# Second-gate broadcast sum moved into the down projection as split F32R matmuls, with keep-busy matmuls before the up projection and a small retiming of attention and column-sum steps

A Trainium2 kernel in raw Bass, reviewed for correctness before it was run.

## The reference

~~~python
import jax, jax.numpy as jnp
from jax import lax
import numpy as np
D_MODEL = 2048
BATCH = 1
SEQ = 256
DEPTH = 1
ATTN_HEADS = 8
ATTN_HEAD_DIM = 128
ATTN_WIDTH = ATTN_HEADS * ATTN_HEAD_DIM
DILATED_PATTERNS = ((128, 1), (512, 4), (2048, 16))
Q_BLOCK = 128
ROPE_THETA = 500000.0
ROT_DIM = ATTN_HEAD_DIM // 4
HGRN_HEADS = 8
HGRN_EXPAND = 128
HGRN_HEAD_V = 128
HGRN_KEY_WIDTH = HGRN_HEADS * HGRN_EXPAND
HGRN_VAL_WIDTH = HGRN_HEADS * HGRN_HEAD_V
HGRN_CHUNK = 64
MIX_WIDTH = ATTN_WIDTH + HGRN_VAL_WIDTH
IN_WIDTH = 3 * ATTN_WIDTH + 2 * HGRN_KEY_WIDTH + 2 * HGRN_VAL_WIDTH
D_FF = 5632
CONV_WIDTH = 3
N_MOD = 6
EPS = 1e-6
kernel_name = "hybrid_dilated_swa_hgrn2_convffn_adaln"
def rms_norm(x, w):
    xf = x.astype(jnp.float32)
    y = xf * lax.rsqrt(jnp.mean(xf * xf, axis=-1, keepdims=True) + EPS)
    return y.astype(x.dtype) * w
def partial_rotary(x, positions):
    inv_freq = 1.0 / (ROPE_THETA ** (jnp.arange(0, ROT_DIM, 2, dtype=jnp.float32) / ROT_DIM))
    ang = positions.astype(jnp.float32)[..., None] * inv_freq
    cos = jnp.cos(ang)[:, :, None, :]
    sin = jnp.sin(ang)[:, :, None, :]
    xf = x[..., :ROT_DIM].astype(jnp.float32)
    x1, x2 = xf[..., : ROT_DIM // 2], xf[..., ROT_DIM // 2:]
    rot = jnp.concatenate([x1 * cos - x2 * sin, x2 * cos + x1 * sin], axis=-1).astype(x.dtype)
    return jnp.concatenate([rot, x[..., ROT_DIM:]], axis=-1)
def dilated_window_attention(q, k, v):
    B, S, H, Dh = q.shape
    nblk = S // Q_BLOCK
    scale = Dh ** -0.5
    qb = q.reshape(B, nblk, Q_BLOCK, H, Dh).transpose(1, 0, 2, 3, 4)
    def one_block(args):
        blk, q_blk = args
        t = blk * Q_BLOCK + jnp.arange(Q_BLOCK, dtype=jnp.int32)
        outs, lses = [], []
        for (w, d) in DILATED_PATTERNS:
            j = jnp.arange(w // d + 1, dtype=jnp.int32)
            idx = t[:, None] - d * j[None, :]
            valid = idx >= 0
            idxc = jnp.maximum(idx, 0)
            kg = jnp.take(k, idxc, axis=1)
            vg = jnp.take(v, idxc, axis=1)
            s = jnp.einsum('bqhd,bqjhd->bhqj', q_blk, kg).astype(jnp.float32) * scale
            s = jnp.where(valid[None, None], s, -jnp.inf)
            lse = jax.nn.logsumexp(s, axis=-1)
            p = jnp.exp(s - lse[..., None])
            outs.append(jnp.einsum('bhqj,bqjhd->bqhd', p.astype(v.dtype), vg).astype(jnp.float32))
            lses.append(lse)
        wmix = jax.nn.softmax(jnp.stack(lses, axis=0), axis=0)
        wmix = wmix.transpose(0, 1, 3, 2)[..., None]
        return jnp.sum(wmix * jnp.stack(outs, axis=0), axis=0).astype(q.dtype)
    o = lax.map(one_block, (jnp.arange(nblk, dtype=jnp.int32), qb))
    return o.transpose(1, 0, 2, 3, 4).reshape(B, S, H * Dh)
def hgrn2(q, f_logit, i, g, lb, gnorm_w):
    B, S, _ = q.shape
    H, K, V, C = HGRN_HEADS, HGRN_EXPAND, HGRN_HEAD_V, HGRN_CHUNK
    n = S // C
    f = lb + (1.0 - lb) * jax.nn.sigmoid(f_logit.astype(jnp.float32))
    log_f = jnp.log(f)
    kk = 1.0 - f
    qf = jax.nn.silu(q.astype(jnp.float32)) * (K ** -0.5)
    vf = i.astype(jnp.float32)
    def to_chunks(a, dim):
        return a.reshape(B, n, C, H, dim).transpose(1, 0, 3, 2, 4)
    qc, kc, lc, vc = to_chunks(qf, K), to_chunks(kk, K), to_chunks(log_f, K), to_chunks(vf, V)
    causal = jnp.tril(jnp.ones((C, C), dtype=bool))[:, :, None]
    def step(state, inp):
        q_c, k_c, l_c, v_c = inp
        b = jnp.cumsum(l_c, axis=2)
        decay = jnp.exp(jnp.where(causal, b[:, :, :, None, :] - b[:, :, None, :, :], -jnp.inf))
        a = jnp.einsum('bhtk,bhsk,bhtsk->bhts', q_c, k_c, decay)
        o = (jnp.einsum('bhtk,bhkv->bhtv', q_c * jnp.exp(b), state)
             + jnp.einsum('bhts,bhsv->bhtv', a, v_c))
        b_last = b[:, :, -1:, :]
        new_state = (jnp.exp(b_last[:, :, 0, :])[..., None] * state
                     + jnp.einsum('bhsk,bhsv->bhkv', k_c * jnp.exp(b_last - b), v_c))
        return new_state, o
    s0 = jnp.zeros((B, H, K, V), jnp.float32)
    _, o = lax.scan(step, s0, (qc, kc, lc, vc))
    o = o.transpose(1, 0, 3, 2, 4).reshape(B, S, H, V)
    o = o * lax.rsqrt(jnp.mean(o * o, axis=-1, keepdims=True) + EPS) * gnorm_w.astype(jnp.float32)
    o = o * jax.nn.silu(g.astype(jnp.float32)).reshape(B, S, H, V)
    return o.reshape(B, S, H * V).astype(q.dtype)
def causal_depthwise_conv(u, w, b):
    S = u.shape[1]
    kw = w.shape[0]
    up = jnp.pad(u, ((0, 0), (kw - 1, 0), (0, 0)))
    return sum(up[:, j:j + S] * w[j] for j in range(kw)) + b
def setup_inputs(seed: int = 0) -> dict:
    key = jax.random.key(seed)
    ks = jax.random.split(key, 16)
    f32 = jnp.float32
    nrm = lambda k, shape, s: jax.random.normal(k, shape, f32) * s
    x = jax.random.normal(ks[0], (BATCH, SEQ, D_MODEL), f32)
    c = jax.random.normal(ks[1], (BATCH, D_MODEL), f32)
    offset = jax.random.randint(ks[2], (BATCH, 1), 0, 1024, dtype=jnp.int32)
    positions = offset + jnp.arange(SEQ, dtype=jnp.int32)[None, :]
    return {
        "x": x,
        "c": c,
        "positions": positions,
        "w_ada": nrm(ks[3], (DEPTH, D_MODEL, N_MOD * D_MODEL), 0.5 * D_MODEL ** -0.5),
        "b_ada": nrm(ks[4], (DEPTH, N_MOD * D_MODEL), 0.01),
        "norm1_w": 1.0 + nrm(ks[5], (DEPTH, D_MODEL), 0.02),
        "w_in": nrm(ks[6], (DEPTH, D_MODEL, IN_WIDTH), D_MODEL ** -0.5),
        "lb_logits": nrm(ks[7], (DEPTH + 1, HGRN_KEY_WIDTH), 0.5),
        "gnorm_w": 1.0 + nrm(ks[8], (DEPTH, HGRN_HEAD_V), 0.02),
        "w_out": nrm(ks[9], (DEPTH, MIX_WIDTH, D_MODEL), MIX_WIDTH ** -0.5),
        "norm2_w": 1.0 + nrm(ks[10], (DEPTH, D_MODEL), 0.02),
        "w_up": nrm(ks[11], (DEPTH, D_MODEL, 2 * D_FF), D_MODEL ** -0.5),
        "conv_w": nrm(ks[12], (DEPTH, CONV_WIDTH, 2 * D_FF), CONV_WIDTH ** -0.5),
        "conv_b": nrm(ks[13], (DEPTH, 2 * D_FF), 0.01),
        "w_down": nrm(ks[14], (DEPTH, D_FF, D_MODEL), D_FF ** -0.5),
        "final_norm_w": 1.0 + nrm(ks[15], (D_MODEL,), 0.02),
    }
def reference(x, c, positions, w_ada, b_ada, norm1_w, w_in, lb_logits, gnorm_w, w_out,
              norm2_w, w_up, conv_w, conv_b, w_down, final_norm_w):
    B, S, _ = x.shape
    lb_all = jnp.cumsum(jax.nn.softmax(lb_logits.astype(jnp.float32), axis=0), axis=0)
    c_act = jax.nn.silu(c)
    for l in range(DEPTH):
        mod = c_act @ w_ada[l] + b_ada[l]
        sh1, sc1, g1, sh2, sc2, g2 = [m[:, None, :] for m in jnp.split(mod, N_MOD, axis=-1)]
        h = rms_norm(x, norm1_w[l]) * (1.0 + sc1) + sh1
        proj = h @ w_in[l]
        o0 = 0
        aq = proj[..., o0:o0 + ATTN_WIDTH]; o0 += ATTN_WIDTH
        ak = proj[..., o0:o0 + ATTN_WIDTH]; o0 += ATTN_WIDTH
        av = proj[..., o0:o0 + ATTN_WIDTH]; o0 += ATTN_WIDTH
        hq = proj[..., o0:o0 + HGRN_KEY_WIDTH]; o0 += HGRN_KEY_WIDTH
        hf = proj[..., o0:o0 + HGRN_KEY_WIDTH]; o0 += HGRN_KEY_WIDTH
        hi = proj[..., o0:o0 + HGRN_VAL_WIDTH]; o0 += HGRN_VAL_WIDTH
        hg = proj[..., o0:o0 + HGRN_VAL_WIDTH]
        qa = partial_rotary(aq.reshape(B, S, ATTN_HEADS, ATTN_HEAD_DIM), positions)
        ka = partial_rotary(ak.reshape(B, S, ATTN_HEADS, ATTN_HEAD_DIM), positions)
        va = av.reshape(B, S, ATTN_HEADS, ATTN_HEAD_DIM)
        y_attn = dilated_window_attention(qa, ka, va)
        y_rec = hgrn2(hq, hf, hi, hg, lb_all[l], gnorm_w[l])
        y_mix = jnp.concatenate([y_attn, y_rec], axis=-1) @ w_out[l]
        x = x + g1 * y_mix
        h = rms_norm(x, norm2_w[l]) * (1.0 + sc2) + sh2
        u = causal_depthwise_conv(h @ w_up[l], conv_w[l], conv_b[l])
        gate, up = u[..., :D_FF], u[..., D_FF:]
        x = x + g2 * ((jax.nn.silu(gate) * up) @ w_down[l])
    return rms_norm(x, final_norm_w)
_drawn_inputs = setup_inputs
def setup_inputs(seed=0):
    import zlib
    import numpy as np
    out = dict(_drawn_inputs(seed))
    spreads = {}
    factors = {'b_ada': 5.189,
     'norm1_w': 8.0,
     'lb_logits': 7.013,
     'gnorm_w': 8.0,
     'norm2_w': 8.0,
     'conv_b': 39.506,
     'final_norm_w': 7.547}
    for name, (base, spread) in spreads.items():
        noise = np.random.default_rng([zlib.crc32(name.encode()), seed]).standard_normal(out[name].shape)
        drawn = base * np.exp(spread * noise) if base else spread * noise
        out[name] = __import__('jax').numpy.asarray(drawn.astype(out[name].dtype))
    for name, factor in factors.items():
        out[name] = (out[name] * factor).astype(out[name].dtype)
    return out
~~~

## The kernel before

This version passed the check below.

Parts that the change does not touch are left out, as marked.

~~~python
from contextlib import ExitStack
import numpy as np
import concourse.bass as bass
from concourse import mybir
F32 = mybir.dt.float32
F32R = mybir.dt.float32r
U8 = mybir.dt.uint8
I32 = mybir.dt.int32
ALU = mybir.AluOpType
ACT = mybir.ActivationFunctionType
AX = mybir.AxisListType
P = 128
SEQ, D, FF = 256, 2048, 5632
KT = D // P
TB = SEQ // P
HEADS, DH = 8, 128
ROT = DH // 4
LEVELS = 8
NF = FF // P
EPS = 1e-6
SCALE = DH ** -0.5
UW = 512
UK = 2
RING = 4
AHEAD = RING
AW = D // 2
HQ, HF, HG, AQ, AK = 0, 8, 16, 24, 32
SH1, SC1, G1, SH2, SC2, G2 = range(6)
GROUPS = (("hq", 0), ("hf", 0), ("hi", 0), ("hq", 1), ("hf", 1), ("hi", 1), ("aq", 0), ("ak", 0), ("av", 0),
          ("aq", 1), ("ak", 1), ("av", 1), ("hg", 0), ("hg", 1))
COLUMN = {"aq": 0, "ak": 1024, "av": 2048, "hq": 3072, "hf": 4096, "hi": 5120, "hg": 6144}
SLOT = {"aq": AQ, "ak": AK, "hq": HQ, "hf": HF}
NG = len(GROUPS)
GROUP = {key: n for n, key in enumerate(GROUPS)}
PROJ_UNITS = NG * 8
EARLY = 3
CHUNKS, CT = 4, 4
PER_CHUNK = 2 * EARLY
EARLY_UNITS = CHUNKS * PER_CHUNK
BANK = [(2, 0, 4)[n] if n < EARLY else n % 2 * 2 for n in range(NG)]
def unit_of(u):
    if u < EARLY_UNITS:
        return u % PER_CHUNK // 2, u // PER_CHUNK * 2 + u % 2
    return u // 8, u % 8
EVAC_AT = [EARLY_UNITS - PER_CHUNK + 2 * n + 1 if n < EARLY else 8 * n + 7 for n in range(NG)]
PC_RING = 12
PE_TILES = ((2, 5, 8, 11), (1, 5, 9, 13), (1, 5, 9, 13), (1, 5, 9, 13))
PC_OF_PE = [c * KT + r for c in range(CHUNKS) for r in PE_TILES[c]]
PC_OF_DVE = [i for i in range(CHUNKS * KT) if i not in PC_OF_PE]
OUT0, UP0 = PROJ_UNITS, PROJ_UNITS + 32
HGRN_AT = [8 * (3 + hd) for hd in range(HEADS)]
ATT_AT = (72, 81, 90, 91, 98, 99, 106, 107)
ATT_S = (7, 7, 5, 7, 5, 7, 5, 7)
ATT_O = (7, 7, 4, 6, 4, 6, 4, 6)
ATT_BUF = (0, 0, 1, 0, 1, 0, 1, 0)
ROPE_OF = (("aq", 0), ("ak", 0), ("aq", 1), ("ak", 1))
ROPES = tuple(8 * GROUP[key] + 8 for key in ROPE_OF)
OUT_PAIRS = (0, 1, 2, 4, 5, 3, 6, 7)
HALVES = ((SH2, 0), (G1, 1), (G1, 0), (SH2, 1), (SC2, 0), (SC2, 1))
COLUMN_HALVES = (0, 3, 4, 5)
def piece_steps():
    at = [EARLY_UNITS - 4 + k for k in range(4)]
    for n in range(3, 9):
        at += [8 * n + k for k in (1, 3, 4, 5, 6, 7)]
    for n in range(9, 11):
        at += [8 * n + k for k in (1, 3, 4, 6, 7)]
    for n in range(11, 14):
        at += [8 * n + k for k in (0, 1, 2, 3, 4, 5, 6)]
    return at + [OUT0 + k for k in range(25)]
PIECE_AT = piece_steps()
assert len(PIECE_AT) == 96
OUT_AT = (OUT0 + 8, OUT0 + 16, OUT0 + 24)
SUM_AT = (PIECE_AT[15] + 3, PIECE_AT[31] + 5, 95, 108, 127, 140)
SUM_BANK = (7, 7, 6, 6, 4, 7)
GATE_OF = (2, 3, 0, 1)
GATE_AT = (PIECE_AT[31] + 3, PIECE_AT[31] + 5, 95, 95)
GATE_BANK = (7, 7, 4, 6)
FINAL_DVE = ((0, slice(0, 768)), (0, slice(768, 1536)), (0, slice(1536, D)), (1, slice(0, 768)), (1, slice(1536, D)))
FINAL_ACT = ((1, slice(768, 1536)),)
class Phase:
    def __init__(self, kind, groups, units, ada, last):
        self.kind, self.groups, self.units, self.ada = kind, groups, units, ada
        self.tiles = 4 if kind == "channel" else 2
        self.unit0, self.tile0, self.pe0, self.ada0, self.chan0 = last
        self.pe_per = units - 1 + self.tiles
    def next(self, ada):
        n = self.groups
        return (self.unit0 + n * self.units, self.tile0 + n * self.tiles, self.pe0 + n * self.pe_per,
# ... lines 89 to 94 left out
UP = Phase("channel", 22, 8, 0, (UP0, 8, UP0, len(PIECE_AT), 0))
DOWN = Phase("token", 4, 22, 0, UP.next(32))
ADA_PAIRS = 8
# ... lines 98 to 115 left out
def constants():
# ... lines 117 to 122 left out
    freq = np.tile(np.concatenate([-inv, inv]), P // ROT)[:, None]
# ... lines 124 to 127 left out
def build(nc, x, c, positions, w_ada, b_ada, norm1_w, w_in, lb_logits, gnorm_w, w_out,
# ... lines 129 to 132 left out
    x1_dram = nc.dram_tensor("x1_spill", (P, TB, D), F32, kind="Internal").ap()
    with ExitStack() as ctx:
        def at(off, name, shape, dt=F32):
            return nc.alloc_sbuf_tensor_at(name, [P] + shape, dt, offset=BASE + off)
        def sem(name):
            return ctx.enter_context(nc.semaphore(name))
        BASE = 16512
        K = 1024
# ... lines 141 to 149 left out
        Z = 96 * K
# ... lines 151 to 176 left out
        mlo_h = at(Z, "mlo_h", [HEADS, SEQ], F32R)
        mhi_a = at(Z + 24 * K, "mhi_a", [HEADS, SEQ], F32R)
        mlo_a = at(Z + 32 * K, "mlo_a", [HEADS, SEQ], F32R)
        g1b = at(Z + 56 * K, "g1b", [AW])
        x1 = at(Z + 40 * K, "x1", [TB, D])
        ytmp = at(Z + 69 * K, "ytmp", [UW])
        htmp = at(Z + 64 * K, "htmp", [2, SEQ])
        diag = at(Z + 66 * K, "diag", [TB, P])
        x1T = at(Z + 72 * K, "x1T", [KT, SEQ])
        x1sq = at(Z + 88 * K + 512, "x1sq", [UW])
        act_hi = at(Z, "act_hi", [NF, SEQ], F32R)
        act_lo = at(Z + 44 * K, "act_lo", [NF, SEQ], F32R)
        gate = at(Z + 88 * K, "gate", [4, SEQ])
        up = at(Z + 92 * K, "up", [4, SEQ])
        acc_g2 = at(Z + 96 * K, "acc_g2", [D])
        junk2 = at(Z + 88 * K, "junk2", [UW])
        xsq = at(Z + 96 * K, "xsq", [UW])
        Q = Z + 104 * K
        ident = at(Q, "ident", [P])
        ones = at(Q + 512, "ones", [P])
        evt = at(Z + 111 * K + 864 - 4 * K, "evt", [4, SEQ])
        lvl = at(Z + 111 * K + 864 - 4 * K, "lvl", [LEVELS, P])
        g1b_later = at(Z + 111 * K + 864 - 4 * K, "g1b_later", [AW])
        NPRM = 65 + 4 * 88
        prm = at(Q + K, "prm", [NPRM])
        small = at(Q + K + 4 * NPRM + 28, "small", [256])
        assert Q + K + 4 * NPRM + 28 + 256 * 4 <= Z + 107 * K + 864 and BASE + Z + 111 * K + 864 <= 229368
        g1q = [g1b[:, 0:UW], g1b[:, UW:], g1b_later[:, 0:UW], g1b_later[:, UW:]]
        lnm, freq = tab[:, 0:3 * P], tab[:, 3 * P:3 * P + 1]
        qp, ks = qk[:, :, 0], qk[:, :, 1]
        n1w, n2w, lbl = prm[:, 16:32], prm[:, 32:48], prm[:, 48:64]
# ... lines 208 to 226 left out
        bank = ctx.enter_context(nc.psum_tensor("bank", [P, 8, 512], F32))
# ... lines 228 to 238 left out
        s_pcp = sem("s_pcp")
        s_pcd = sem("s_pcd")
        s_diag0 = sem("s_diag0")
        s_gate = sem("s_gate")
        s_a = [sem(f"s_a{j}") for j in range(RING)]
        s_hi = sem("s_hi")
        s_lo = sem("s_lo")
        s_ada = sem("s_ada")
        s_pe = sem("s_pe")
        s_ev = sem("s_ev")
        s_evt = sem("s_evt")
        s_evac = sem("s_evac")
        s_acch = [sem("s_acch0"), sem("s_acch1")]
        s_accg = sem("s_accg")
        s_red = sem("s_red")
        s_redc = sem("s_redc")
        s_col = sem("s_col")
        s_colr = sem("s_colr")
        s_g1 = sem("s_g1")
        s_v = sem("s_v")
        s_s = sem("s_s")
        s_p = sem("s_p")
        s_prmT = sem("s_prmT")
        s_prm = sem("s_prm")
        s_csilu = sem("s_csilu")
        s_lbd = sem("s_lbd")
        s_lbe = sem("s_lbe")
        s_lb = sem("s_lb")
        s_ms = sem("s_ms")
        s_rt = sem("s_rt")
        s_xT = sem("s_xT")
# ... lines 270 to 342 left out
        def _(sp):
# ... lines 344 to 356 left out
            def load_piece(p):
                mod, half = HALVES[p // 16]
                row = p % 16 * P
                if p < RING:
                    sp.wait_ge(s_h, KT)
                sp.wait_ge(s_ada, p + 1)
                sp.dma_start(araw[:, p % RING],
                             w_ada[row:row + P, mod * D + half * AW:mod * D + (half + 1) * AW]).then_inc(s_a[p % RING], 16)
# ... lines 365 to 400 left out
            def load_ada(number, slot, mod, row, half):
                sp.wait_ge(s_ada, number + 1)
                src = w_ada[bass.ds(row, P), mod * D + half * AW:mod * D + (half + 1) * AW]
                sp.dma_start(araw[:, slot], src).then_inc(s_a[slot], 16)
# ... lines 405 to 426 left out
        def _(gp):
            st = Steps(gp, s_p)
            gp.memset(ones[:], 1.0).then_inc(s_cst, 1)
            gp.memset(epsc, EPS).then_inc(s_cst, 1)
            def init_acc(a, mod, done):
# ... lines 432 to 495 left out
        def _(act):
# ... lines 497 to 504 left out
            def hi_part(slot, count, ready=None):
                act.wait_ge(s_w[slot], count)
                if ready is not None:
                    act.wait_ge(s_pe, ready)
                act.activation(whi[:, slot], wraw[:, slot], ACT.Copy).then_inc(s_hi, 1)
            def hi_ahead(ph, unit0, i, j, pe0, loads):
                hi_part((unit0 + j) % RING, i * loads + ((unit0 + j) // RING + 1) * 16, slot_free(ph, pe0, j))
# ... lines 512 to 521 left out
            for k in range(KT // 2):
                act.wait_ge(s_xT, k + 1)
                act.activation(xT[:, 2 * k:2 * k + 2, :], ps[2 + k % 4][:, :].rearrange("p (a t) -> p a t", a=2),
                               ACT.Copy).then_inc(s_xTc, 1)
            def first_hi(v):
                hi_part(v % RING, (v // RING + 1) * 16, v - RING + 1 if v >= RING else None)
# ... lines 528 to 544 left out
            def evacuate(n):
                name, g = GROUPS[n]
                act.wait_ge(s_pe, EVAC_AT[n] + 1)
                for q in range(2):
                    src = ps[BANK[n] + q]
                    if name in ("hi", "av"):
                        col = (name == "av") * HEADS * DH + g * UW
                        act.activation(vtok[:, q, col:col + UW], src, ACT.Copy).then_inc(s_ev, 1)
                    elif name == "hg":
                        act.activation(gtok[:, q, g * UW:(g + 1) * UW], src, ACT.Silu).then_inc(s_ev, 1)
                    else:
                        first = SLOT[name] + 4 * g + 2 * q
                        func = {"hq": ACT.Silu, "hf": ACT.Sigmoid, "aq": ACT.Copy, "ak": ACT.Copy}[name]
                        act.activation(proj[:, first:first + 2, :], src.rearrange("p (a t) -> p a t", a=2), func).then_inc(s_ev, 1)
            def x1_squares(g, b):
                act.wait_ge(s_x1, 2 * g + b + 1)
                if g or b:
                    act.wait_ge(s_x1sq, 2 * g + b)
                act.activation(x1sq[:], x1[:, b, g * UW:(g + 1) * UW], ACT.Square, accum_out=ssg[:, b, g:g + 1]).then_inc(s_x1sq, 1)
            def x1_columns(g):
                for q in range(2):
                    act.wait_ge(s_x1T, 2 * g + q + 1)
                    act.activation(x1T[:, 4 * g + 2 * q:4 * g + 2 * q + 2, :],
                                   ps[4 + 2 * (g % 2) + q].rearrange("p (a t) -> p a t", a=2), ACT.Copy).then_inc(s_x1Tc, 1)
            for s in range(PER_CHUNK * (CHUNKS - 1), UP0):
                v = s + AHEAD
# ... lines 571 to 579 left out
                for hd in range(HEADS):
# ... lines 581 to 590 left out
                    if s == s0:
# ... lines 592 to 594 left out
                        act.activation(ks[:, 0].rearrange("p (n c) -> p n c", c=2), decays(0), ACT.Identity,
                                       bias=ones[:, 0:1], scale=-1.0).then_inc(s_ks, 1)
                    elif s == s0 + 9:
                        act.wait_ge(s_mB, hd + 1)
                        for b in range(TB):
                            for r0, w, col in ((0, 32, 0), (64, 32, 0), (0, 64, 1)):
                                src = ps[5][r0:r0 + w, (2 * col + b) * P + r0 + w:(2 * col + b) * P + r0 + 2 * w]
                                act.activation(amat[r0:r0 + w, b * P + r0 + w:b * P + r0 + 2 * w], src, ACT.Copy).then_inc(s_mC, 1)
                        act.wait_ge(s_cross, hd + 1)
                        act.activation(amat[:, 2 * P:], ps[6][:, 0:P], ACT.Copy).then_inc(s_crossC, 1)
                    elif s == s0 + 11:
                        act.wait_ge(s_o, hd + 1)
# ... lines 607 to 610 left out
                        act.wait_ge(s_scA, hd + 1)
                        act.activation(proj[:, HQ + hd, :], ps[6][:, 0:SEQ], ACT.Copy).then_inc(s_oc, 1)
                if s == HGRN_AT[HEADS - 1] + 17:
                    st.wait()
                    act.activation(ord_, oss, ACT.Sqrt, bias=epsq, scale=1.0 / DH).then_inc(s_ort, 1)
                for a in range(HEADS):
# ... lines 617 to 626 left out
                    elif s == s0 + 4:
                        act.wait_ge(s_rden, a + 1)
                        act.activation(prob[buf][:, 0:P], prob[buf][:, 0:P], ACT.Copy, scale=rden[buf][:, 0:1]).then_inc(s_pn, 1)
                        act.activation(prob[buf][:, P:], prob[buf][:, P:], ACT.Copy, scale=rden[buf][:, 1:2]).then_inc(s_pn, 1)
                    elif s == s0 + 6:
                        act.wait_ge(s_pT, a + 1)
                        if before:
                            act.wait_ge(s_ao, before[-1] + 1)
                        act.activation(probT[buf][:], ps[ATT_S[a]][:, 0:3 * P], ACT.Copy).then_inc(s_pTc, 1)
                    elif s == s0 + 8:
                        act.wait_ge(s_ao, a + 1)
                        act.activation(mhi_a[:, a, :], ps[ATT_O[a]][:, 0:SEQ], ACT.Copy).then_inc(s_amh, 1)
                for e in range(4):
                    if s == GATE_AT[e] + 1:
                        act.wait_ge(s_gate, e + 1)
                        act.activation(g1q[GATE_OF[e]], ps[GATE_BANK[e]], ACT.Copy).then_inc(s_g1, 1)
                for half, at_, banks in ((0, 107, (0, 1)), (1, 115, (5, 7))):
                    if s == at_:
# ... lines 645 to 671 left out
            def ffn_half(i, half, finished, first=0):
                pe0 = (i * 2 + half) * ph.pe_per + ph.pe0
                banks = bank[:, 4 - 4 * half:8 - 4 * half, 256:512]
                for j in range(AHEAD + first, 8 + AHEAD):
                    hi_ahead(ph, ph.unit0 + half * 8, i, j, pe0, 64)
                    if j == AHEAD and finished:
                        if half:
                            act.wait_ge(s_convu, i + 1)
                        else:
                            act.wait_ge(s_convg, i)
                        act.activation(evt[:], banks, ACT.Copy).then_inc(s_evt, 1)
                    if j == AHEAD + 5:
                        if half:
                            act.wait_ge(s_convg, i + 1)
                            act.activation(gate[:], gate[:], ACT.Silu).then_inc(s_silu, 1)
                        elif finished:
                            act.wait_ge(s_prod, i)
                            act.activation(act_hi[:, bass.ds(i * 4 - 4, 4), :], up[:], ACT.Copy).then_inc(s_acthi, 1)
            ffn_half(0, 0, False, 4)
            ffn_half(0, 1, True)
            with act.Fori(1, ph.groups // 2) as i:
                ffn_half(i, 0, True)
                ffn_half(i, 1, True)
            def final_squares(g):
                if g == 0:
                    act.wait_ge(s_red, CHUNKS + 1)
                for b in range(TB):
                    final_square(g, b)
            def final_square(g, b):
                act.wait_ge(s_xg, 2 * g + b + 1)
                if g or b:
                    act.wait_ge(s_xsq, 2 * g + b)
                act.activation(xsq[:], xr[:, b, g * UW:(g + 1) * UW], ACT.Square, accum_out=ssf[:, b, g:g + 1]).then_inc(s_xsq, 1)
            ph = DOWN
            for g in range(ph.groups):
                for j in range(AHEAD, ph.units + AHEAD):
                    if g == 0 and j == AHEAD:
                        act.wait_ge(s_convg, 11)
                        act.activation(evt[:], bank[:, 4:8, 256:512], ACT.Copy).then_inc(s_evt, 1)
                    unit = ph.unit0 + g * ph.units + j
                    if unit < ph.unit0 + ph.groups * ph.units:
                        hi_part(unit % RING, (unit // RING + 1) * 16, slot_free(ph, ph.pe0 + g * ph.pe_per, j))
                    if g == 0 and j == AHEAD + 5:
                        act.wait_ge(s_prod, 11)
                        act.activation(act_hi[:, NF - 4:, :], up[:], ACT.Copy).then_inc(s_acthi, 1)
                    if g and j == AHEAD + 2:
                        final_squares(g - 1)
# ... lines 719 to 725 left out
            for n, (b, cols) in enumerate(FINAL_ACT):
                act.activation(xr[:, b, cols], xr[:, b, cols], ACT.Copy, scale=ss[:, b:b + 1]).then_inc(s_fina, 1)
                act.wait_ge(s_fina, n + 1)
                act.dma_start(out_tok[:, b, cols], xr[:, b, cols]).then_inc(s_out, 16)
        @block.tensor
        def _(pe):
# ... lines 732 to 746 left out
            def chunk_columns(c):
                pe.wait_ge(s_pcd, sum(i < (c + 1) * KT for i in PC_OF_DVE))
                for k in range(2 * CT):
                    last = pe.matmul(ps[6 + c % 2][:, k:k + 1], acc_c[:, c % 2, k * P:(k + 1) * P], ones[:, 0:1],
                                     start=False, stop=True, skip_group_check=True)
                last.then_inc(s_red, 1)
            pe.wait_ge(s_csilu, 1)
            first_piece(2)
# ... lines 755 to 826 left out
            def hgrn_out(hd):
# ... lines 828 to 833 left out
                pe.matmul(ps[6][:, P:SEQ], amat[:, 2 * P:], vtok[:, 0, cols], start=True, stop=False)
                pe.matmul(ps[6][:, P:SEQ], amat[:, P:2 * P], vtok[:, 1, cols], start=False, stop=True).then_inc(s_o, 1)
            def hgrn_transposes(half, banks):
                pe.wait_ge(s_y, 8 * half + 8)
# ... lines 838 to 879 left out
            def column_sums(hh):
                pe.wait_ge(s_ada, 16 * (hh + 1) + 4)
                if hh == 3:
                    pe.wait_ge(s_amix, 6)
                elif hh > 3:
                    pe.wait_ge(s_x1Tc, 2 * hh - 6)
                for k in range(8):
                    col = hh % 2 * AW + k * P
                    last = pe.matmul(col2[hh][:, k:k + 1], acc[:, col:col + P], ones[:, 0:1], start=True, stop=True)
                last.then_inc(s_col, 1)
            def gate_rows(e):
                pe.wait_ge(s_ada, 16 * (e // 2 + 2) + 4)
                if e == 0:
                    pe.wait_ge(s_colr, 1)
                elif e == 1:
                    pe.wait_ge(s_g1, 1)
                elif e == 2:
                    pe.wait_ge(s_mB, HEADS)
                    pe.wait_ge(s_mC, 6 * HEADS)
                else:
                    pe.wait_ge(s_oc, HEADS)
                col = GATE_OF[e] * UW
                pe.matmul(ps[GATE_BANK[e]], ones[:], acc[:, col:col + UW], start=True, stop=True).then_inc(s_gate, 1)
            def x1_transposes(g):
                if g < 2:
                    pe.wait_ge(s_amix, HEADS)
                    pe.wait_ge(s_hmix, 4)
                else:
                    pe.wait_ge(s_x1Tc, 2 * g - 2)
                    pe.wait_ge(s_colr, 1 + g)
                for b in range(TB):
                    pe.wait_ge(s_x1, 2 * g + b + 1)
                    for k in range(4):
                        col = k % 2 * SEQ + b * P
                        ins = pe.transpose(ps[4 + 2 * (g % 2) + k // 2][:, col:col + P],
                                           x1[:, b, (4 * g + k) * P:(4 * g + k + 1) * P], ident[:])
                        if b and k % 2:
                            ins.then_inc(s_x1T, 1)
            def after(s):
                for g in range(3):
                    if s == OUT_AT[g] + 3:
                        x1_transposes(g)
                for hd in range(HEADS):
                    if s == HGRN_AT[hd] + 3:
                        scores_a(hd)
                    elif s == HGRN_AT[hd] + 7:
                        scores_b(hd)
# ... lines 927 to 968 left out
            for g in range(4):
                for j in range(8):
                    u = OUT0 + 8 * g + j
                    if j == 0:
# ... lines 973 to 976 left out
                        else:
                            pe.wait_ge(s_evac, 2 * (g - 1) + 4)
                    pe.wait_ge(s_lo, u + 1)
                    pair = OUT_PAIRS[j]
# ... lines 981 to 986 left out
                    after(u)
            def channel_unit_by_tiles(unit, h_done, bank0):
                slot = unit % RING
                pe.wait_ge(s_lo, unit + 1)
# ... lines 991 to 998 left out
                last.then_inc(s_pe, 1)
            def channel_group(ph, i, h_done, bank0=0, reuse=4, j0=0):
                for j in range(j0, ph.units):
                    slot = (ph.unit0 + j) % RING
                    pe.wait_ge(s_hi, i * ph.units + (ph.unit0 + j + 1))
                    pe.wait_ge(s_h, h_done + UK * (j + 1))
                    for f in range(4):
                        if j == 0:
                            pe.wait_ge(s_evac, i * 4 + (ph.tile0 + f - reuse + 1 + 4))
                        for k in range(UK):
                            kk = j * UK + k
                            pe.matmul(ps[bank0 + f], whi[:, slot, k, f * P:(f + 1) * P], h[:, kk].rearrange("p a t -> p (a t)"),
                                      start=(kk == 0), stop=False, skip_group_check=True)
                    pe.wait_ge(s_lo, i * ph.units + (ph.unit0 + j + 1))
                    for f in range(4):
                        for k in range(UK):
                            kk = j * UK + k
                            last = pe.matmul(ps[bank0 + f][:, 0:SEQ], wlo[:, slot, k, f * P:(f + 1) * P], h[:, kk, 0, :],
                                             start=False, stop=(kk == KT - 1), skip_group_check=True)
                        if j == ph.units - 1:
                            last.then_inc(s_pe, 1)
                    if j < ph.units - 1:
                        last.then_inc(s_pe, 1)
            def down_group(ph, i, hi, lo, unit0, bank0, reuse, ready, tail=False):
                for j in range(ph.units - (RING if tail else 0)):
                    slot = (unit0 + j) % RING
                    pe.wait_ge(s_lo, i * ph.units + (ph.unit0 + j + 1))
                    pe.wait_ge(s_h, ready(j))
                    for b in range(TB):
                        if j == 0:
                            pe.wait_ge(s_evac, i * 2 + (ph.tile0 + b - reuse + 1 + 4))
                        for k in range(UK):
                            kk = j * UK + k
                            first, end = kk == 0, kk == ph.units * UK - 1
                            pe.matmul(ps[bank0 + b], hi(kk, b), whi[:, slot, k, :], start=first, stop=False)
                            pe.matmul(ps[bank0 + b], hi(kk, b), wlo[:, slot, k, :], start=False, stop=False)
                            last = pe.matmul(ps[bank0 + b], lo(kk, b), whi[:, slot, k, :], start=False, stop=end)
                        if j == ph.units - 1:
                            last.then_inc(s_pe, 1)
                    if j < ph.units - 1:
                        last.then_inc(s_pe, 1)
            x1_transposes(3)
            pe.wait_ge(s_x1Tc, 6)
            for b in range(TB):
                pe.wait_ge(s_diag, b + 1)
                last = pe.matmul(ps[4][:, b * P:(b + 1) * P], ones[:], diag[:, b], start=True, stop=True)
            last.then_inc(s_row, 1)
            ph = UP
            pe.wait_ge(s_evac, ph.tile0 + 4)
            channel_unit_by_tiles(UP0, KT, 0)
            channel_group(ph, 0, KT, 0, 8, j0=1)
            channel_group(Group(ph, 1), 0, KT, 4, 8)
            with pe.Fori(1, ph.groups // 2) as i:
                for half in range(2):
                    pe_group = Group(ph, half)
                    channel_group(pe_group, i * 2, KT, 4 * half, 8)
            pe.wait_ge(s_ada, DOWN.ada0 + 4)
            pe.wait_ge(s_evac, DOWN.tile0 - 4 + 4)
            for q in range(4):
                last = pe.matmul(ps[q], ones[:], acc_g2[:, q * UW:(q + 1) * UW], start=True, stop=True)
            last.then_inc(s_red, 1)
            ph = DOWN
            for g in range(ph.groups):
                if g == 2:
                    pe.wait_ge(s_redc, 5)
                down_group(ph, g, lambda k, b: act_hi[:, k, b * P:(b + 1) * P], lambda k, b: act_lo[:, k, b * P:(b + 1) * P],
                           ph.unit0 + g * ph.units, (4, 6, 0, 2)[g], 2 if g == 0 else 6,
                           lambda j: 2 * KT + (UK * j) // 4 + 1, g == 3)
            for b in range(TB):
                for j in range(ph.units - RING, ph.units):
                    slot = (ph.unit0 + 3 * ph.units + j) % RING
                    pe.wait_ge(s_lo, ph.unit0 + 3 * ph.units + j + 1)
                    for k in range(UK):
                        kk, tok = j * UK + k, slice(b * P, (b + 1) * P)
                        pe.matmul(ps[2 + b], act_hi[:, kk, tok], whi[:, slot, k, :], start=False, stop=False)
                        pe.matmul(ps[2 + b], act_hi[:, kk, tok], wlo[:, slot, k, :], start=False, stop=False)
# ... lines 1075 to 1077 left out
        def _(dve):
# ... lines 1079 to 1089 left out
            def bound_logits():
                st.then(dve.tensor_tensor(lbm, lbl[:, 0:8], lbl[:, 8:16], ALU.max))
                st.do(dve.tensor_tensor(lbe[:, 0:8], lbl[:, 0:8], lbm, ALU.subtract))
                dve.tensor_tensor(lbe[:, 8:16], lbl[:, 8:16], lbm, ALU.subtract).then_inc(s_lbd, 1)
            def bound():
                dve.wait_ge(s_lbe, 1)
# ... lines 1096 to 1099 left out
            def angles():
                posf, ang, turns, wrap = rtmp[:, 0, :], sinr[:], cosr[:], rtmp[:, 1, :]
                MAGIC = 1.5 * 2 ** 23
# ... lines 1103 to 1112 left out
                PI = float(np.float32(3.1415925))
# ... lines 1114 to 1118 left out
            def lo_part(unit, slot, ready):
                dve.wait_ge(s_hi, unit)
                dve.wait_ge(s_pe, ready)
                dve.tensor_tensor(wlo[:, slot], wraw[:, slot], whi[:, slot].bitcast(F32), ALU.subtract).then_inc(s_lo, 1)
            def first_piece(i):
                c, r = i // KT, i % KT
                dve.wait_ge(s_pc[i % PC_RING], (i // PC_RING + 1) * 16)
                a, new = acc_c[:, c % 2], pc[:, i % PC_RING].rearrange("p m n -> p (m n)")
                if r == 0:
                    if c >= 2:
                        dve.wait_ge(s_red, c - 1)
                    ins = dve.tensor_scalar(a, new, csilu[:, r:r + 1], None, ALU.mult)
                else:
# ... lines 1132 to 1134 left out
            def chunk(c):
                cols, sums = slice(CT * c, CT * c + CT), ps[6 + c % 2]
                dve.wait_ge(s_red, c + 1)
                st.do(dve.tensor_tensor(B1[:, cols], sums[:, 0:CT], b_shift[:, cols], ALU.add))
                st.then(dve.tensor_tensor(acol, sums[:, CT:2 * CT], b_scale[:, cols], ALU.add))
                dve.tensor_tensor(A1[:, cols], acol, n1w[:, cols], ALU.mult).then_inc(s_redc, 1)
                for k in range(CT * c, CT * c + CT):
                    dve.wait_ge(s_ht, k + 1)
                    dve.wait_ge(s_hhi, k + 1)
                    dve.tensor_tensor(h[:, k, 1, :], htmp0[:, k % 2], h[:, k, 0, :].bitcast(F32), ALU.subtract).then_inc(s_h, 1)
            def first_lo(v):
                dve.wait_ge(s_hi, v + 1)
                dve.tensor_tensor(wlo[:, v], wraw[:, v], whi[:, v].bitcast(F32), ALU.subtract).then_inc(s_lo, 1)
            dve.wait_ge(s_csilu, 1)
            for r in range(KT):
# ... lines 1150 to 1184 left out
            def piece(p):
# ... lines 1186 to 1189 left out
                dve.wait_ge(s_a[p % RING], (p // RING + 1) * 16)
                dve.wait_ge(s_ada, p + 4)
                dve.scalar_tensor_tensor(out=a, in0=araw[:, p % RING], scalar=csilu[:, r:r + 1], in1=a,
                                         op0=ALU.mult, op1=ALU.add).then_inc(s_ada, 1)
            def second_norm(hh):
                dve.wait_ge(s_col, COLUMN_HALVES.index(hh) + 1)
# ... lines 1196 to 1269 left out
            def hgrn_low(half, banks):
                for q in range(2):
                    heads = slice(4 * half + 2 * q, 4 * half + 2 * q + 2)
                    dve.wait_ge(s_hmh, 2 * half + q + 1)
                    dve.scalar_tensor_tensor(out=mlo_h[:, heads, :], in0=ps[banks[q]].rearrange("p (a t) -> p a t", a=2),
                                             scalar=gn, in1=mhi_h[:, heads, :].bitcast(F32),
                                             op0=ALU.mult, op1=ALU.subtract).then_inc(s_hmix, 1)
            def out_columns(g):
                dve.wait_ge(s_xre, 16)
                dve.wait_ge(s_g1, 4)
                for b in range(TB):
# ... lines 1281 to 1285 left out
                    if g or b:
                        dve.wait_ge(s_x1, 2 * g + b)
                    dve.tensor_tensor(ytmp[:], ps[g % 2 * 2 + b], g1q[g], ALU.mult).then_inc(s_evac, 1)
                    dve.wait_ge(s_evac, 2 * g + b + 1 + 4)
                    dve.tensor_tensor(x1[:, b, cols], x1[:, b, cols], ytmp[:], ALU.add).then_inc(s_x1, 1)
            dve.wait_ge(s_lvm, 1)
# ... lines 1292 to 1346 left out
            for b in range(TB):
                dve.tensor_scalar(diag[:, b], ident[:], ss[:, b:b + 1], None, ALU.mult).then_inc(s_diag, 1)
            dve.wait_ge(s_row, 1)
            for k in range(KT + 1):
                if k < KT:
                    if k % 2 == 0:
                        dve.wait_ge(s_x1Tc, k // 2 + 1)
                    if k >= 2:
                        dve.wait_ge(s_h, KT + k - 1)
                    dve.scalar_tensor_tensor(out=htmp[:, k % 2], in0=x1T[:, k, :], scalar=A2[:, k:k + 1], in1=ps[4][:, 0:SEQ],
                                             op0=ALU.mult, op1=ALU.mult).then_inc(s_ht, 1)
                if k >= 1:
                    dve.wait_ge(s_hhi, KT + k)
                    dve.scalar_tensor_tensor(out=h[:, k - 1, 1, :], in0=htmp[:, (k - 1) % 2], scalar=B2[:, k - 1:k],
                                             in1=h[:, k - 1, 0, :].bitcast(F32), op0=ALU.add, op1=ALU.subtract).then_inc(s_h, 1)
                if k in (4, 7):
                    v = UP0 + AHEAD - 2 + k // 7
# ... lines 1364 to 1367 left out
            def ada(a, mine, slot, count, row, half):
                dve.wait_ge(s_a[slot], count)
                dve.wait_ge(s_ada, mine)
                cols = slice(half * AW, (half + 1) * AW)
                dve.scalar_tensor_tensor(out=a[:, cols], in0=araw[:, slot], scalar=csilu[:, bass.ds(row, 1)],
                                         in1=a[:, cols], op0=ALU.mult, op1=ALU.add).then_inc(s_ada, 1)
            ph = UP
            chan_groups = 0
            def conv_step(i, half, step):
# ... lines 1377 to 1379 left out
                if step == 0:
                    dve.wait_ge(s_evt, i * 2 + (chan_groups + half + 1))
                    dve.tensor_tensor(evt[:], bank[:, 4 * half:4 * half + 4, 0:SEQ], evt[:], ALU.add).then_inc(s_evac, 4)
                elif step == 1:
                    dve.wait_ge(s_evac, i * 8 + (ph.tile0 + 4 * half + 4 + 4))
                    for f in range(4):
                        st.do(dve.tensor_scalar(dst[:, f, :], evt[:, f, :], w(2, f), cb[:, bass.ds(i * 4 + (half * NF + f), 1)],
# ... lines 1387 to 1406 left out
                elif step == 6 and half:
                    dve.wait_ge(s_acthi, i + 1)
                    dve.wait_ge(s_prod, i + 1)
                    tiles = bass.ds(i * 4, 4)
                    dve.tensor_tensor(act_lo[:, tiles, :], up[:], act_hi[:, tiles, :].bitcast(F32), ALU.subtract).then_inc(s_h, 1)
            def ffn_half(i, half, finished, with_ada, first=0):
                pe0 = (i * 2 + half) * ph.pe_per + ph.pe0
# ... lines 1414 to 1427 left out
            PER = 22
# ... lines 1429 to 1449 left out
                    elif e == b:
                        dve.scalar_tensor_tensor(out=xr[:, b, cols], in0=xr[:, b, cols], scalar=ss[:, b:b + 1], in1=fnb[:, cols],
                                                 op0=ALU.mult, op1=ALU.mult).then_inc(s_fin, 1)
            last = ph.groups // 2 - 1
            ph_down = DOWN
            for g in range(ph_down.groups):
                pe0 = ph_down.pe0 + g * ph_down.pe_per
                for j in range(AHEAD, ph_down.units + AHEAD):
                    if g == 0 and j == AHEAD:
                        conv_step(last, 1, 0)
                    unit = ph_down.unit0 + g * ph_down.units + j
                    if unit < ph_down.unit0 + ph_down.groups * ph_down.units:
                        lo_part(unit + 1, unit % RING, slot_free(ph_down, pe0, j))
                    if g == 0 and AHEAD < j < AHEAD + 7:
                        conv_step(last, 1, j - AHEAD)
                    if g == 0 and AHEAD + 9 <= j < AHEAD + 13:
                        q = j - AHEAD - 9
                        dve.wait_ge(s_red, CHUNKS + 1)
                        ins = dve.tensor_copy(g2b[:, q * UW:(q + 1) * UW], ps[q])
                        if q < 3:
                            st.do(ins)
                        else:
                            ins.then_inc(s_redc, 1)
                    if g and j == AHEAD + 4:
                        for b in range(TB):
                            cols = slice((g - 1) * UW, g * UW)
                            dve.wait_ge(s_xsq, 2 * g - 1 + b)
                            st.do(dve.tensor_tensor(xr[:, b, cols], xr[:, b, cols], fnb[:, cols], ALU.mult))
                if g == 0:
                    dve.wait_ge(s_xr, 32)
                    dve.wait_ge(s_redc, 5)
                for b in range(TB):
# ... lines 1482 to 1486 left out
                    if g or b:
                        dve.wait_ge(s_xg, 2 * g + b)
                    dve.tensor_tensor(junk2[:], ps[(4, 6, 0, 2)[g] + b], g2b[:, cols], ALU.mult).then_inc(s_evac, 1)
                    dve.wait_ge(s_evac, ph_down.tile0 + g * 2 + b + 1 + 4)
                    dve.tensor_tensor(xr[:, b, cols], xr[:, b, cols], junk2[:], ALU.add).then_inc(s_xg, 1)
                    if g == 3:
                        last_norm(b)
_INS = ["x", "c", "positions", "w_ada", "b_ada", "norm1_w", "w_in", "lb_logits", "gnorm_w", "w_out",
        "norm2_w", "w_up", "conv_w", "conv_b", "w_down", "final_norm_w"]
def kernel(**inputs):
# ... lines 1497 to 1503 left out
    for name, a in [(n, _np.ascontiguousarray(inputs[n])) for n in _INS] + [("tab_f32", f32), ("tab_lv", lv)]:
        arrays[f"in_{name}"] = a
        args.append(nc.dram_tensor(f"in_{name}", a.shape, _mybir.dt.from_np(a.dtype), kind="ExternalInput").ap())
    args.append(nc.dram_tensor("out_0", (1, SEQ, D), _mybir.dt.float32, kind="ExternalOutput").ap())
# ... lines 1508 to 1511 left out
~~~

## The change

The broadcast sum of `acc_g2` no longer stands between the up and down projections as four plain fp32 matmuls. ScalarE and VectorE split `acc_g2` into `g2hi` and `g2lo`, and TensorE sums both against an F32R copy of the ones after the eighth unit of the first down group. Short dummy matmuls in bank 5 keep TensorE active while it waits for the second norm. Attention heads 0 and 5 and one column sum move by a step to fit the schedule better.

~~~diff
--- before.py
+++ after.py
@@ -48,9 +48,9 @@
 PC_OF_PE = [c * KT + r for c in range(CHUNKS) for r in PE_TILES[c]]
 PC_OF_DVE = [i for i in range(CHUNKS * KT) if i not in PC_OF_PE]
 OUT0, UP0 = PROJ_UNITS, PROJ_UNITS + 32
 HGRN_AT = [8 * (3 + hd) for hd in range(HEADS)]
-ATT_AT = (72, 81, 90, 91, 98, 99, 106, 107)
+ATT_AT = (71, 81, 90, 91, 98, 100, 106, 107)
 ATT_S = (7, 7, 5, 7, 5, 7, 5, 7)
 ATT_O = (7, 7, 4, 6, 4, 6, 4, 6)
 ATT_BUF = (0, 0, 1, 0, 1, 0, 1, 0)
 ROPE_OF = (("aq", 0), ("ak", 0), ("aq", 1), ("ak", 1))
@@ -69,9 +69,9 @@
     return at + [OUT0 + k for k in range(25)]
 PIECE_AT = piece_steps()
 assert len(PIECE_AT) == 96
 OUT_AT = (OUT0 + 8, OUT0 + 16, OUT0 + 24)
-SUM_AT = (PIECE_AT[15] + 3, PIECE_AT[31] + 5, 95, 108, 127, 140)
+SUM_AT = (PIECE_AT[15] + 3, PIECE_AT[31] + 5, 95, 109, 127, 140)
 SUM_BANK = (7, 7, 6, 6, 4, 7)
 GATE_OF = (2, 3, 0, 1)
 GATE_AT = (PIECE_AT[31] + 3, PIECE_AT[31] + 5, 95, 95)
 GATE_BANK = (7, 7, 4, 6)
@@ -188,8 +188,11 @@
         act_lo = at(Z + 44 * K, "act_lo", [NF, SEQ], F32R)
         gate = at(Z + 88 * K, "gate", [4, SEQ])
         up = at(Z + 92 * K, "up", [4, SEQ])
         acc_g2 = at(Z + 96 * K, "acc_g2", [D])
+        g2hi = at(16 * K, "g2hi", [D], F32R)
+        g2lo = at(24 * K, "g2lo", [D], F32R)
+        onesr = at(Z + 106 * K, "onesr", [P], F32R)
         junk2 = at(Z + 88 * K, "junk2", [UW])
         xsq = at(Z + 96 * K, "xsq", [UW])
         Q = Z + 104 * K
         ident = at(Q, "ident", [P])
@@ -250,8 +253,10 @@
         s_evac = sem("s_evac")
         s_acch = [sem("s_acch0"), sem("s_acch1")]
         s_accg = sem("s_accg")
         s_red = sem("s_red")
+        s_g2h = sem("s_g2h")
+        s_g2l = sem("s_g2l")
         s_redc = sem("s_redc")
         s_col = sem("s_col")
         s_colr = sem("s_colr")
         s_g1 = sem("s_g1")
@@ -691,8 +696,11 @@
             ffn_half(0, 1, True)
             with act.Fori(1, ph.groups // 2) as i:
                 ffn_half(i, 0, True)
                 ffn_half(i, 1, True)
+            act.wait_ge(s_ada, DOWN.ada0 + 4)
+            act.activation(onesr[:], ones[:], ACT.Copy).then_inc(s_g2h, 1)
+            act.activation(g2hi[:], acc_g2[:], ACT.Copy).then_inc(s_g2h, 1)
             def final_squares(g):
                 if g == 0:
                     act.wait_ge(s_red, CHUNKS + 1)
                 for b in range(TB):
@@ -899,16 +907,22 @@
                 else:
                     pe.wait_ge(s_oc, HEADS)
                 col = GATE_OF[e] * UW
                 pe.matmul(ps[GATE_BANK[e]], ones[:], acc[:, col:col + UW], start=True, stop=True).then_inc(s_gate, 1)
+            def keep_busy(n):
+                for _ in range(n):
+                    pe.matmul(ps[5][:, 0:P], ones[:], ones[:], start=True, stop=True)
             def x1_transposes(g):
                 if g < 2:
                     pe.wait_ge(s_amix, HEADS)
                     pe.wait_ge(s_hmix, 4)
                 else:
                     pe.wait_ge(s_x1Tc, 2 * g - 2)
                     pe.wait_ge(s_colr, 1 + g)
                 for b in range(TB):
+                    if g == 3:
+                        pe.wait_ge(s_x1Tc, 6)
+                        keep_busy((2, 4)[b])
                     pe.wait_ge(s_x1, 2 * g + b + 1)
                     for k in range(4):
                         col = k % 2 * SEQ + b * P
                         ins = pe.transpose(ps[4 + 2 * (g % 2) + k // 2][:, col:col + P],
@@ -1018,8 +1032,32 @@
                         if j == ph.units - 1:
                             last.then_inc(s_pe, 1)
                     if j < ph.units - 1:
                         last.then_inc(s_pe, 1)
+            x1_transposes(3)
+            keep_busy(6)
+            for b in range(TB):
+                pe.wait_ge(s_diag, b + 1)
+                last = pe.matmul(ps[4][:, b * P:(b + 1) * P], ones[:], diag[:, b], start=True, stop=True)
+            last.then_inc(s_row, 1)
+            ph = UP
+            keep_busy(6)
+            pe.wait_ge(s_evac, ph.tile0 + 4)
+            channel_unit_by_tiles(UP0, KT, 0)
+            channel_group(ph, 0, KT, 0, 8, j0=1)
+            channel_group(Group(ph, 1), 0, KT, 4, 8)
+            with pe.Fori(1, ph.groups // 2) as i:
+                for half in range(2):
+                    pe_group = Group(ph, half)
+                    channel_group(pe_group, i * 2, KT, 4 * half, 8)
+            def second_gate():
+                pe.wait_ge(s_g2l, 1)
+                pe.wait_ge(s_evac, DOWN.tile0 - 4 + 4)
+                for q in range(4):
+                    cols = slice(q * UW, (q + 1) * UW)
+                    pe.matmul(ps[q], onesr[:], g2hi[:, cols], start=True, stop=False)
+                    last = pe.matmul(ps[q], onesr[:], g2lo[:, cols], start=False, stop=True)
+                last.then_inc(s_red, 1)
             def down_group(ph, i, hi, lo, unit0, bank0, reuse, ready, tail=False):
                 for j in range(ph.units - (RING if tail else 0)):
                     slot = (unit0 + j) % RING
                     pe.wait_ge(s_lo, i * ph.units + (ph.unit0 + j + 1))
@@ -1036,28 +1074,10 @@
                         if j == ph.units - 1:
                             last.then_inc(s_pe, 1)
                     if j < ph.units - 1:
                         last.then_inc(s_pe, 1)
-            x1_transposes(3)
-            pe.wait_ge(s_x1Tc, 6)
-            for b in range(TB):
-                pe.wait_ge(s_diag, b + 1)
-                last = pe.matmul(ps[4][:, b * P:(b + 1) * P], ones[:], diag[:, b], start=True, stop=True)
-            last.then_inc(s_row, 1)
-            ph = UP
-            pe.wait_ge(s_evac, ph.tile0 + 4)
-            channel_unit_by_tiles(UP0, KT, 0)
-            channel_group(ph, 0, KT, 0, 8, j0=1)
-            channel_group(Group(ph, 1), 0, KT, 4, 8)
-            with pe.Fori(1, ph.groups // 2) as i:
-                for half in range(2):
-                    pe_group = Group(ph, half)
-                    channel_group(pe_group, i * 2, KT, 4 * half, 8)
-            pe.wait_ge(s_ada, DOWN.ada0 + 4)
-            pe.wait_ge(s_evac, DOWN.tile0 - 4 + 4)
-            for q in range(4):
-                last = pe.matmul(ps[q], ones[:], acc_g2[:, q * UW:(q + 1) * UW], start=True, stop=True)
-            last.then_inc(s_red, 1)
+                    if i == 0 and j == 7:
+                        second_gate()
             ph = DOWN
             for g in range(ph.groups):
                 if g == 2:
                     pe.wait_ge(s_redc, 5)
@@ -1461,8 +1481,11 @@
                     if unit < ph_down.unit0 + ph_down.groups * ph_down.units:
                         lo_part(unit + 1, unit % RING, slot_free(ph_down, pe0, j))
                     if g == 0 and AHEAD < j < AHEAD + 7:
                         conv_step(last, 1, j - AHEAD)
+                    if g == 0 and j == AHEAD + 3:
+                        dve.wait_ge(s_g2h, 2)
+                        dve.tensor_tensor(g2lo[:], acc_g2[:], g2hi[:].bitcast(F32), ALU.subtract).then_inc(s_g2l, 1)
                     if g == 0 and AHEAD + 9 <= j < AHEAD + 13:
                         q = j - AHEAD - 9
                         dve.wait_ge(s_red, CHUNKS + 1)
                         ins = dve.tensor_copy(g2b[:, q * UW:(q + 1) * UW], ps[q])
~~~

## The check

The check is the build for the chip, then a run in the instruction-level simulator with its race detector on. The run must end, and the outputs must be finite and agree with the reference within bounds. The ways it can end:

A. it passes
B. a data race: two accesses to the same memory (SBUF, PSUM or DRAM) that nothing orders, a PSUM bank conflict among them
C. a semaphore race: a wait that different increments can meet, or an increment or clear that is not ordered with a wait and can change what the wait sees
D. deadlock or hang: instructions wait on each other for ever, whether the build finds the cycle, the simulator stops, or the run times out
E. NaN or inf turns up in an output or on the way
F. wrong values: finite, but they differ from the reference by more than the check allows
G. a read of memory that was never written or still holds another tile's data, or an access out of bounds
H. the build refuses the kernel: no space, an operand or instruction that the hardware rules do not allow, or a check of the builder such as low-precision accumulation
I. the chip stops the program with an error

## The review, before the run

**SBUF placement of the new tensors (highest risk).** All addresses here are set by hand, so each overlay must land on dead bytes.

`onesr = at(Z + 106 * K, "onesr", [P], F32R)` covers Z+106K to Z+106K+512. `Q = Z + 104 * K` and `prm = at(Q + K, "prm", [NPRM])` with `NPRM = 65 + 4 * 88` = 417 columns, or 1668 bytes. `prm` therefore covers Z+105K to Z+106K+644. `onesr` lies wholly inside `prm`, on columns 256 to 383.

The first 65 columns hold the small vectors (`n1w` 16:32, `n2w` 32:48, `lbl` 48:64). The remaining 4×88 fit three convolution taps and the bias, 88 tiles each. That definition is not shown, but `cb` is indexed by plain tile number, which fits blocks of 88. The blocks start at 65, 153, 241 and 329.

The last up half uses tiles 40+44+f = 84..87, so its columns are 149–152, 237–240, 325–328 and 413–416. Columns 325–328 are inside `onesr`. With conv_w before conv_b they are tap 2, the current-token tap.

**Is that column still needed when ScalarE writes it?** ScalarE writes `onesr` right after its `Fori`. Only afterwards, at `g == 0 and j == AHEAD`, does it copy the last `evt` and increment `s_evt`. VectorE's `conv_step(last, 1, 0)` waits on `s_evt`, and step 1 then reads `w(2, f)`. The write always comes first, so VectorE reads 1.0 in place of the weight.

This is ordered, so the race detector has nothing to report. Earlier reads by `conv_step(last, 0, ...)` precede ScalarE's `act.wait_ge(s_convg, i + 1)` at i=10. The bytes are initialised and finite, so there is no NaN.

**Size of the error.** 512 of 5632 up channels take 1.0 instead of a weight of spread 0.58. The change in `up` there is about as large as `up` itself. That is roughly sqrt(512/5632) ≈ 0.3 of the FFN branch, and `norm2_w` scaled by 8 makes that branch large against the residual. Rounding bounds cannot absorb it.

**`g2hi`, `g2lo` at 16K–32K.** The owner of this range is not shown. `h` (32K), the three weight rings (48K) and `araw` (16K) add up to Z = 96K. Either `araw` or half of `h` would be dead here: the `s_ada` wait covers `araw`, and the slot waits cover nearly all of `h`. A clash with the loads of `xr` or `fnb` remains possible.

**Semaphores.** `s_g2h` gets two increments, and VectorE waits for 2. `s_g2l` gets one, and PE waits for 1. ScalarE's `DOWN.ada0 + 4` is the count PE used before. `s_red` still reaches `CHUNKS + 1`.

**Deadlock.** PE waits for `s_g2l` after unit 7. VectorE produces it at j = 7, after `lo_part` for unit 7, which needs only PE unit 3. The copies to `g2b` start at j = 13, after PE has passed the second gate. No cycle.

**PSUM.** `second_gate` writes banks 0–3 while down group 0 accumulates in 4 and 5. The `s_evac` wait is kept. `keep_busy` writes bank 5 only after `s_x1Tc` reaches 6, when ScalarE has read banks 4 and 5. The transposes of g = 3 use 6 and 7, and the diag rows use 4.

**acc_g2 reuse.** `xsq` overlays it, but `final_squares` waits for `s_red`, which follows both reads of `acc_g2`.

**Numerics and operands.** The hi/lo split matches the weight path, and both matmul operands are F32R. This is safe.

**Retiming.** Head 5 moves to 100 and its column sum to 109, keeping the old distance. `column_sums(3)` still waits for `s_amix` 6. Head 0 at 71 follows the ropes at 56 and 64. No new cycle appears in the lines shown.

**Least trusted place:** the address of `onesr`.

A 7%, B 6%, C 1%, D 2%, E 1%, F 80%, G 2%, H 1%, I 0%

Forecast: F

## The result

The version read memory that it had not written, or went out of bounds.

~~~text
RuntimeError: Attempt to read data for sbuf tensor prm_112 (id: 69) accessed memory that's potentially conflicting with
  - onesr_104 (line 136, 
~~~

## The repair

A later version passed the same check. Against the failing version:

~~~diff
--- before.py
+++ after.py
@@ -185,19 +185,19 @@
         x1T = at(Z + 72 * K, "x1T", [KT, SEQ])
         x1sq = at(Z + 88 * K + 512, "x1sq", [UW])
         act_hi = at(Z, "act_hi", [NF, SEQ], F32R)
         act_lo = at(Z + 44 * K, "act_lo", [NF, SEQ], F32R)
         gate = at(Z + 88 * K, "gate", [4, SEQ])
         up = at(Z + 92 * K, "up", [4, SEQ])
         acc_g2 = at(Z + 96 * K, "acc_g2", [D])
         g2hi = at(16 * K, "g2hi", [D], F32R)
         g2lo = at(24 * K, "g2lo", [D], F32R)
-        onesr = at(Z + 106 * K, "onesr", [P], F32R)
+        onesr = at(Z + 104 * K, "onesr", [P], F32R)
         junk2 = at(Z + 88 * K, "junk2", [UW])
         xsq = at(Z + 96 * K, "xsq", [UW])
         Q = Z + 104 * K
         ident = at(Q, "ident", [P])
         ones = at(Q + 512, "ones", [P])
         evt = at(Z + 111 * K + 864 - 4 * K, "evt", [4, SEQ])
         lvl = at(Z + 111 * K + 864 - 4 * K, "lvl", [LEVELS, P])
         g1b_later = at(Z + 111 * K + 864 - 4 * K, "g1b_later", [AW])
         NPRM = 65 + 4 * 88
~~~

## Why

The fault is the address in `onesr = at(Z + 106 * K, "onesr", [P], F32R)`. Those bytes belong to `prm`, and `prm` still has to be read.

**The overlap.** `Q = Z + 104 * K`, and `prm` is placed at `Q + K`, which is Z+105K. `NPRM = 65 + 4 * 88` gives 417 columns, or 1668 bytes, so `prm` ends at Z+106K+644. `onesr` takes 512 bytes from Z+106K. It covers `prm` columns 256 to 383 and no other tensor printed in that area.

**What the columns hold.** The lines that slice the convolution taps and the bias out of `prm` are left out. `cb` is indexed by plain tile number, `i * 4 + (half * NF + f)`, which fits four blocks of 88 starting at columns 65, 153, 241 and 329. In the last up half, i = 10 and half = 1, so the tiles are 84 to 87. In the third block these are columns 325 to 328, inside `onesr`. In the other blocks they fall outside it.

**The order.** ScalarE leaves its `Fori`, waits on `s_ada` and writes `onesr`. Later in its program, in the first down group, it copies the last `evt` and raises `s_evt`.

`s_evt` gets one increment in the peeled pair and 20 in the loop, since i runs from 1 to 10 with two halves each. The copy in the down phase makes 22. `conv_step(last, 1, 0)` waits for 10·2 + 0 + 1 + 1 = 22, so it follows the `onesr` write. Step 1 then reads `w(2, f)` through `prm`.

The bytes are written and the order is fixed, but their latest writer is another tensor. The simulator stops at a read of `prm`: "Attempt to read data for sbuf tensor prm_112 (id: 69) accessed memory that's potentially conflicting with" `onesr_104`. No output is compared.

**The repair.** Its one changed line puts `onesr` at Z+104K. That is exactly the 512 bytes of `ident`, which ends where `ones` begins.

The printed uses of `ident` in this part of the kernel are the transposes in `x1_transposes` and the `diag` products. All of them precede the up projection. ScalarE's waits during the up loop, and its `s_ada` wait before the write, come after them. `prm` is therefore no longer overwritten and, by the printed uses, no live tensor takes the damage, so this is a cure and not a way round the checker.

No other line changed between the failing and the passing version. The `g2hi`/`g2lo` addresses, the `keep_busy` matmuls, `second_gate` and the retimed tables all stand in the version that passes, so none of them caused this failure.

**Not settled.** The message is cut off and names no reading instruction. Its "line 136" is, by the printed line count, the `return` in the `at` helper, so it gives only the allocation site. That the read is tap 2 of tiles 84 to 87 follows from the order above and the block layout. The run does not show it.

## On a chip

By the code, a chip would be harmed silently: in the last up half VectorE would multiply by 1.0 in place of one convolution tap for four channel tiles, and the output would be finite but wrong. This rests on the addresses and the order in the code together with the inferred column layout. It was not run on a chip.

## The review in hindsight

The review named the cause. It found `onesr` inside `prm`, worked out columns 256 to 383, placed the late read in `conv_step(last, 1, ...)`, and called the `onesr` address the least trusted place. It still chose F, giving 80% to wrong values and 2% to G.

"This is ordered, so the race detector has nothing to report" and "The bytes are initialised and finite, so there is no NaN" are right as far as they go. The gap is the step from there to F: of the guards before the output comparison, the review discusses just the race detector and the NaN fill for this overlap. It did not ask which tensor the simulator holds those bytes to belong to.

The code gave the answer before any run. `prm` and `onesr` are separate named allocations made through `at`, one is written over the other, and the next read goes through the older name. The simulator refuses this read however well it is ordered. The error estimate of about 0.3 of the FFN branch describes what the review expected if nothing stopped the read, and the run never got that far.

## What to carry to other kernels

When a new tensor is placed by hand in a packed SBUF map, compute its byte range against every neighbour, and for each overlap find the last read of the old tensor, including work that trails a loop into the next phase. A semaphore order between the new write and the old read does not make the overlay safe: the simulator here stopped at the read although the write came first and the bytes were initialised. Look for bytes whose owner has no reads or writes left, as the repair does with `ident`, and check that the owner's last accesses are ordered before the new write.
